# Start-up and mixer DMA issue order on the sync engine, with explicit activation-table preloads on ScalarE

A Trainium2 kernel in raw Bass, reviewed for correctness before it was run.

## The reference

~~~python
import math
import jax, jax.numpy as jnp
from jax import lax
import numpy as np
D_MODEL = 1024
BATCH = 1
SEQ = 256
DEPTH = 2
HEAD_DIM = 64
FOX_HEADS = 8
SB_HEADS = 8
DIFF_HEADS = 4
DIFF_VDIM = 2 * HEAD_DIM
FOX_WIDTH = FOX_HEADS * HEAD_DIM
SB_WIDTH = SB_HEADS * HEAD_DIM
DIFF_QK_WIDTH = DIFF_HEADS * 2 * HEAD_DIM
DIFF_V_WIDTH = DIFF_HEADS * DIFF_VDIM
BRANCH_WIDTH = 512
N_BRANCHES = 3
Q_BLOCK = 128
FFN_DIM = 3584
N_EXPERTS = 8
TOP_K = 2
RMS_EPS = 1e-6
ALIBI_MAX_BIAS = 8.0
N_DENSE = (DEPTH + 1) // 2
N_MOE = DEPTH // 2
SPLIT_SIZES = (FOX_WIDTH, FOX_WIDTH, FOX_WIDTH, FOX_HEADS,
               SB_WIDTH, SB_WIDTH, SB_WIDTH,
               DIFF_QK_WIDTH, DIFF_QK_WIDTH, DIFF_V_WIDTH,
               N_BRANCHES * D_MODEL)
IN_DIM = sum(SPLIT_SIZES)
kernel_name = 'hybrid_fox_stickbreak_diffattn_moe_block'
def rmsnorm(x, g):
    xf = x.astype(jnp.float32)
    ms = jnp.mean(xf * xf, axis=-1, keepdims=True)
    return (xf * lax.rsqrt(ms + RMS_EPS) * g.astype(jnp.float32)).astype(x.dtype)
def to_heads(t, n_heads):
    b, s, _ = t.shape
    return t.reshape(b, s, n_heads, -1).transpose(0, 2, 1, 3)
def from_heads(t):
    b, h, s, d = t.shape
    return t.transpose(0, 2, 1, 3).reshape(b, s, h * d)
def block_positions(t0, t1):
    t_idx = t0 + jnp.arange(t1 - t0)[:, None]
    s_idx = jnp.arange(t1)[None, :]
    return t_idx, s_idx
def fox_attention(q, k, v, log_f):
    seq = q.shape[2]
    cum_f = jnp.cumsum(log_f, axis=-1)
    scale = HEAD_DIM ** -0.5
    outs = []
    for blk in range(seq // Q_BLOCK):
        t0, t1 = blk * Q_BLOCK, (blk + 1) * Q_BLOCK
        t_idx, s_idx = block_positions(t0, t1)
        logits = jnp.einsum('bhtd,bhsd->bhts', q[:, :, t0:t1], k[:, :, :t1]).astype(jnp.float32) * scale
        logits = logits + cum_f[:, :, t0:t1, None] - cum_f[:, :, None, :t1]
        logits = jnp.where(s_idx <= t_idx, logits, -jnp.inf)
        p = jax.nn.softmax(logits, axis=-1)
        outs.append(jnp.einsum('bhts,bhsd->bhtd', p.astype(v.dtype), v[:, :, :t1]))
    return jnp.concatenate(outs, axis=2)
def stick_breaking_attention(q, k, v):
    seq = q.shape[2]
    scale = HEAD_DIM ** -0.5
    outs = []
    for blk in range(seq // Q_BLOCK):
        t0, t1 = blk * Q_BLOCK, (blk + 1) * Q_BLOCK
        t_idx, s_idx = block_positions(t0, t1)
        z = jnp.einsum('bhtd,bhsd->bhts', q[:, :, t0:t1], k[:, :, :t1]).astype(jnp.float32) * scale
        mask = s_idx < t_idx
        log_stay = jnp.where(mask, jax.nn.log_sigmoid(-z), 0.0)
        tail = lax.cumsum(log_stay, axis=3, reverse=True) - log_stay
        log_a = jax.nn.log_sigmoid(z) + tail
        a = jnp.where(mask, jnp.exp(log_a), 0.0)
        outs.append(jnp.einsum('bhts,bhsd->bhtd', a.astype(v.dtype), v[:, :, :t1]))
    return jnp.concatenate(outs, axis=2)
def alibi_slopes(n_heads):
    h = jnp.arange(1, n_heads + 1, dtype=jnp.float32)
    return jnp.exp2(-ALIBI_MAX_BIAS * h / n_heads)
def diff_attention(q, k, v, lam):
    seq = q.shape[2]
    scale = HEAD_DIM ** -0.5
    q1, q2 = q[..., :HEAD_DIM], q[..., HEAD_DIM:]
    k1, k2 = k[..., :HEAD_DIM], k[..., HEAD_DIM:]
    slopes = alibi_slopes(q.shape[1])[:, None, None]
    outs = []
    for blk in range(seq // Q_BLOCK):
        t0, t1 = blk * Q_BLOCK, (blk + 1) * Q_BLOCK
        t_idx, s_idx = block_positions(t0, t1)
        mask = s_idx <= t_idx
        bias = -slopes * (t_idx - s_idx).astype(jnp.float32)
        l1 = jnp.einsum('bhtd,bhsd->bhts', q1[:, :, t0:t1], k1[:, :, :t1]).astype(jnp.float32) * scale + bias
        l2 = jnp.einsum('bhtd,bhsd->bhts', q2[:, :, t0:t1], k2[:, :, :t1]).astype(jnp.float32) * scale + bias
        p1 = jax.nn.softmax(jnp.where(mask, l1, -jnp.inf), axis=-1)
        p2 = jax.nn.softmax(jnp.where(mask, l2, -jnp.inf), axis=-1)
        p = p1 - lam * p2
        outs.append(jnp.einsum('bhts,bhsd->bhtd', p.astype(v.dtype), v[:, :, :t1]))
    return jnp.concatenate(outs, axis=2)
def hybrid_mixer(h, w_in, fox_f_bias, diff_lambda, diff_subln_g, w_branch, w_out, lam_init):
    proj = h @ w_in
    offsets = np.cumsum(SPLIT_SIZES)[:-1].tolist()
    fq, fk, fv, ff, sq, sk, sv, dq, dk, dv, gl = jnp.split(proj, offsets, axis=-1)
    log_f = jax.nn.log_sigmoid(ff.astype(jnp.float32) + fox_f_bias.astype(jnp.float32)).transpose(0, 2, 1)
    o_fox = from_heads(fox_attention(to_heads(fq, FOX_HEADS), to_heads(fk, FOX_HEADS),
                                     to_heads(fv, FOX_HEADS), log_f))
    o_sb = from_heads(stick_breaking_attention(to_heads(sq, SB_HEADS), to_heads(sk, SB_HEADS),
                                               to_heads(sv, SB_HEADS)))
    dl = diff_lambda.astype(jnp.float32)
    lam = jnp.exp(jnp.sum(dl[0] * dl[1])) - jnp.exp(jnp.sum(dl[2] * dl[3])) + lam_init
    o_d = diff_attention(to_heads(dq, DIFF_HEADS), to_heads(dk, DIFF_HEADS), to_heads(dv, DIFF_HEADS), lam)
    o_diff = from_heads(rmsnorm(o_d, diff_subln_g) * (1.0 - lam_init))
    branches = jnp.stack([o_fox, o_sb, o_diff], axis=2)
    projected = jnp.einsum('bsnc,ncd->bsnd', branches, w_branch)
    gates = jax.nn.sigmoid(gl.reshape(gl.shape[0], gl.shape[1], N_BRANCHES, D_MODEL))
    merged = jnp.sum(gates * projected, axis=2)
    return merged @ w_out
def swiglu(h, w_gate, w_up, w_down):
    return (jax.nn.silu(h @ w_gate) * (h @ w_up)) @ w_down
def moe_swiglu(h, router, w_gate, w_up, w_down):
    logits = (h @ router).astype(jnp.float32)
    top_vals, top_idx = lax.top_k(logits, TOP_K)
    weights = jax.nn.softmax(top_vals, axis=-1)
    combine = jnp.sum(jax.nn.one_hot(top_idx, N_EXPERTS, dtype=jnp.float32) * weights[..., None], axis=-2)
    out = jnp.zeros_like(h)
    for e in range(N_EXPERTS):
        out = out + combine[..., e:e + 1].astype(h.dtype) * swiglu(h, w_gate[e], w_up[e], w_down[e])
    return out
def ada_modulation(c, w, b):
    mod = jax.nn.silu(c) @ w + b
    shift, scale, gate = jnp.split(mod, 3, axis=-1)
    return shift[:, None, :], scale[:, None, :], gate[:, None, :]
def setup_inputs(seed: int = 0) -> dict:
    key = jax.random.key(seed)
    ks = jax.random.split(key, 20)
    f32 = jnp.float32
    def nrm(k, shape, s):
        return jax.random.normal(k, shape, f32) * s
    return {
        'x': nrm(ks[0], (BATCH, SEQ, D_MODEL), 1.0),
        'c': nrm(ks[1], (BATCH, D_MODEL), 1.0),
        'w_ada': nrm(ks[2], (DEPTH, 2, D_MODEL, 3 * D_MODEL), D_MODEL ** -0.5),
        'b_ada': nrm(ks[3], (DEPTH, 2, 3 * D_MODEL), 0.01),
        'norm_g': 1.0 + nrm(ks[4], (DEPTH, 4, D_MODEL), 0.02),
        'w_in': nrm(ks[5], (DEPTH, D_MODEL, IN_DIM), D_MODEL ** -0.5),
        'fox_f_bias': 2.0 + nrm(ks[6], (DEPTH, FOX_HEADS), 0.5),
        'diff_lambda': nrm(ks[7], (DEPTH, 4, HEAD_DIM), 0.1),
        'diff_subln_g': 1.0 + nrm(ks[8], (DEPTH, DIFF_VDIM), 0.02),
        'w_branch': nrm(ks[9], (DEPTH, N_BRANCHES, BRANCH_WIDTH, D_MODEL), BRANCH_WIDTH ** -0.5),
        'w_out': nrm(ks[10], (DEPTH, D_MODEL, D_MODEL), D_MODEL ** -0.5),
        'ffn_w_gate': nrm(ks[11], (N_DENSE, D_MODEL, FFN_DIM), D_MODEL ** -0.5),
        'ffn_w_up': nrm(ks[12], (N_DENSE, D_MODEL, FFN_DIM), D_MODEL ** -0.5),
        'ffn_w_down': nrm(ks[13], (N_DENSE, FFN_DIM, D_MODEL), FFN_DIM ** -0.5),
        'moe_router': nrm(ks[14], (N_MOE, D_MODEL, N_EXPERTS), D_MODEL ** -0.5),
        'moe_w_gate': nrm(ks[15], (N_MOE, N_EXPERTS, D_MODEL, FFN_DIM), D_MODEL ** -0.5),
        'moe_w_up': nrm(ks[16], (N_MOE, N_EXPERTS, D_MODEL, FFN_DIM), D_MODEL ** -0.5),
        'moe_w_down': nrm(ks[17], (N_MOE, N_EXPERTS, FFN_DIM, D_MODEL), FFN_DIM ** -0.5),
    }
def reference(x, c, w_ada, b_ada, norm_g, w_in, fox_f_bias, diff_lambda, diff_subln_g,
              w_branch, w_out, ffn_w_gate, ffn_w_up, ffn_w_down,
              moe_router, moe_w_gate, moe_w_up, moe_w_down):
    for layer in range(DEPTH):
        lam_init = 0.8 - 0.6 * math.exp(-0.3 * layer)
        shift, scale, gate = ada_modulation(c, w_ada[layer, 0], b_ada[layer, 0])
        h = rmsnorm(x, norm_g[layer, 0]) * (1.0 + scale) + shift
        y = hybrid_mixer(h, w_in[layer], fox_f_bias[layer], diff_lambda[layer], diff_subln_g[layer],
                         w_branch[layer], w_out[layer], lam_init)
        x = x + gate * rmsnorm(y, norm_g[layer, 1])
        shift, scale, gate = ada_modulation(c, w_ada[layer, 1], b_ada[layer, 1])
        h = rmsnorm(x, norm_g[layer, 2]) * (1.0 + scale) + shift
        if layer % 2 == 0:
            i = layer // 2
            y = swiglu(h, ffn_w_gate[i], ffn_w_up[i], ffn_w_down[i])
        else:
            i = layer // 2
            y = moe_swiglu(h, moe_router[i], moe_w_gate[i], moe_w_up[i], moe_w_down[i])
        x = x + gate * rmsnorm(y, norm_g[layer, 3])
    return x
_drawn_inputs = setup_inputs
def setup_inputs(seed=0):
    import zlib
    import numpy as np
    out = dict(_drawn_inputs(seed))
    spreads = {}
    factors = {}
    for name, (base, spread) in spreads.items():
        noise = np.random.default_rng([zlib.crc32(name.encode()), seed]).standard_normal(out[name].shape)
        drawn = base * np.exp(spread * noise) if base else spread * noise
        out[name] = __import__('jax').numpy.asarray(drawn.astype(out[name].dtype))
    for name, factor in factors.items():
        out[name] = (out[name] * factor).astype(out[name].dtype)
    return out
~~~

## The kernel before

This version passed the check below.

Parts that the change does not touch are left out, as marked.

~~~python
import math
from contextlib import ExitStack
import concourse.bass as bass
from concourse import mybir
F32 = mybir.dt.float32
F32R = mybir.dt.float32r
I32 = mybir.dt.int32
ACT = mybir.ActivationFunctionType
ALU = mybir.AluOpType
AX = mybir.AxisListType
P = 128
D = 1024
SEQ = 256
TILES = SEQ // P
KC = D // P
HEAD = 64
NE = 8
FFN = 3584
NB = 512
UC = 2
FB = FFN // NB
HALF = D // NB
FOX, SB, DIFF = range(3)
EPS = 1e-6
MASKED = -float(2 ** 100)
FAR = -1e38
RAW = 6
SPLIT = 4
AHEAD = SPLIT - 1
ADA = 2
MIX_UNITS = 80
STEP_UNITS = 12
PASS_UNITS = STEP_UNITS * FB
MAX_OVER = 3
COLS = 1 + NE + MAX_OVER + 1
W_OFF = {}
# ... lines 37 to 41 left out
JOBS = [(kind, n, 0) for n in range(3) for kind in "qkv"]
for _n in range(3):
    for _c in range(HALF):
        JOBS += [("br", _n, _c), ("gl", _n, _c)]
JOBS += [("out", 0, 0), ("out", 0, 1)]
UNITS = []
for _j, (_kind, _n, _c) in enumerate(JOBS[:-2]):
    _k = 4 if _kind == "br" else KC
    UNITS += [(_j, c, c == 0, c + UC == _k) for c in range(0, _k, UC)]
for _lo in (0, 4):
    for _c in range(HALF):
        UNITS += [(len(JOBS) - 2 + _c, c, c == 0, c + UC == KC) for c in (_lo, _lo + UC)]
assert len(UNITS) == MIX_UNITS
JOB_END = {u[0]: i for i, u in enumerate(UNITS)}
HEADS = [(FOX, h) for h in range(8)] + [(SB, h) for h in range(8)] + [(DIFF, h) for h in range(4)]
SCORE_AT = [13, 14, 16, 17, 19, 20, 22, 23] + [26, 27, 29, 30, 32, 33, 35, 36] + [39, 42, 45, 48]
def mixer_events():
    ev = [(0, "ff"), (1, "logf"), (2, "lam"), (3, "cum"), (4, "cumT"), (4, "lam2")]
    for n in range(3):
        e = 12 * n
        ev += [(e + 3, "evac", 3 * n), (e + 7, "evac", 3 * n + 1), (e + 11, "evac", 3 * n + 2)]
        ev += [(e + 5, "qkT", n, 0, 0), (e + 6, "qkT", n, 0, 1), (e + 9, "qkT", n, 1, 0), (e + 10, "qkT", n, 1, 1)]
    for k, at in enumerate(SCORE_AT):
        late = HEADS[k][0] == DIFF
        ev += [(at, "scores", k), (at + 1, "exp", k), (at + 3 + late, "probsT", k), (at + 5 + late, "values", k)]
        if late:
            ev.append((at + 2, "combine", k))
    ev += [(29, "oT", 0, 0), (30, "oT", 0, 1), (44, "oT", 1, 0), (45, "oT", 1, 1)]
    ev += [(55, "diffnorm"), (56, "diffscale"), (58, "oT", 2, 0), (59, "oT", 2, 1)]
    for n in range(3):
        for c in range(HALF):
            ev.append((JOB_END[9 + 4 * n + 2 * c + 1], "merge", n, c))
    ev += [(69, "mergedT", 0), (75, "mergedT", 1)]
    order = {"evac": 0, "merge": 0, "values": 2, "probsT": 3, "oT": 4, "qkT": 5, "scores": 6}
    return sorted(ev, key=lambda x: (x[0], order.get(x[1], 1)))
EVENTS = mixer_events()
T_USES = [e[1:] for e in EVENTS if e[1] in ("ff", "cum", "cumT", "qkT", "probsT", "oT")]
T_AT = {key: i for i, key in enumerate(T_USES)}
NT = len(T_USES)
NH = len(HEADS)
ADA_MIX = {0: [(0, 2), (1, 0), (1, 1), (1, 2)], 1: [(2, 2), (3, 0), (3, 1), (3, 2)]}
MIX_PIECES = 4 * KC
FFN_PIECES = 2 * KC
PIECE_AT = [2 + 2 * i for i in range(MIX_PIECES)]
def region(s, part):
    return part if part < 2 else 2 + s % 2
def build(nc, x, c, w_ada, b_ada, norm_g, w_in, fox_f_bias, diff_lambda, diff_subln_g, w_branch,
          w_out, ffn_w_gate, ffn_w_up, ffn_w_down, moe_router, moe_w_gate, moe_w_up, moe_w_down, out):
    lam_init = [0.8 - 0.6 * math.exp(-0.3 * layer) for layer in range(2)]
    ctx = ExitStack()
    with ctx:
        def sb(name, shape, dt=F32, into=ctx):
            return into.enter_context(nc.sbuf_tensor(name, shape, dt))
        def sem(name):
            return ctx.enter_context(nc.semaphore(name))
        xs = sb("xs", [P, TILES, D])
        h = sb("h", [P, TILES, D])
        hT_hi = sb("hT_hi", [P, KC, SEQ], F32R)
        hT_lo = sb("hT_lo", [P, KC, SEQ], F32R)
        raw = sb("raw", [P, RAW, UC, NB])
        w_hi = sb("w_hi", [P, SPLIT, UC, NB], F32R)
        w_lo = sb("w_lo", [P, SPLIT, UC, NB], F32R)
        ada_piece = sb("ada_piece", [P, ADA, D])
        ada_sum = sb("ada_sum", [P, 4, D])
        ada_bias = sb("ada_bias", [P, D])
        mod_scale = sb("mod_scale", [P, D])
        mod_shift = sb("mod_shift", [P, D])
        mod_gate = sb("mod_gate", [P, D])
        g_pre = sb("g_pre", [P, D])
        g_post = sb("g_post", [P, D])
        c_col = sb("c_col", [P, KC])
        c_silu = sb("c_silu", [P, KC])
        ident = sb("ident", [P, P])
        ident_r = sb("ident_r", [P, P], F32R)
        ones = sb("ones", [P, P])
        tri = sb("tri", [P, P])
        tri_strict = sb("tri_strict", [P, P])
        stat = sb("stat", [P, 16])
        zero_r = sb("zero_r", [P, NB], F32R)
        c_cur = sb("c_cur", [P, 1])
        eps_col = sb("eps_col", [P, 1])
        one_col = sb("one_col", [P, 1])
        mix = ExitStack()
        values_in = sb("values_in", [P, 2, TILES, NB], into=mix)
        qkT = sb("qkT", [P, 2, 2, 4, SEQ], into=mix)
        staged = sb("staged", [P, TILES, NB], into=mix)
        oT_hi = sb("oT_hi", [P, 4, SEQ], F32R, into=mix)
# ... lines 129 to 186 left out
        ps = ctx.enter_context(nc.psum_tensor("ps", [P, 8, NB], F32))
# ... lines 188 to 193 left out
        start_landed = [sem(f"start_landed{i}") for i in range(KC)]
        start_used, x_landed, c_landed = sem("start_used"), sem("x_landed"), sem("c_landed")
        small_landed, gpre_landed, gpost_landed = sem("small_landed"), sem("gpre_landed"), sem("gpost_landed")
        router_landed, consts_ready, mixconst_ready = sem("router_landed"), sem("consts_ready"), sem("mixconst_ready")
        mask_ready, c_ready = sem("mask_ready"), sem("c_ready")
        sums_bcast, gate_ready, shift_ready, scale_ready = (
# ... lines 200 to 232 left out
        MIX_AT = [0, MIX_UNITS + PASS_UNITS]
        FFN_AT = [MIX_UNITS, 2 * MIX_UNITS + PASS_UNITS]
        PIECE0 = [0, MIX_PIECES, MIX_PIECES + FFN_PIECES]
        BIAS0 = [2, 6, 8]
        PIECES_BY_END = [MIX_PIECES, MIX_PIECES + FFN_PIECES, 2 * MIX_PIECES + FFN_PIECES,
                         2 * MIX_PIECES + FFN_PIECES]
        def place(u):
            const, step, pas = u
# ... lines 241 to 268 left out
        def ada_rows(s):
            return w_ada[s // 2, s % 2].rearrange("(p k) n -> k p n", k=KC)
        def rows_of_g(layer, k):
            return norm_g[layer, k:k + 1, :].partition_broadcast(P)
        def job_reads(layer, j):
# ... lines 274 to 278 left out
        def _(sp):
            def load_unit(u, src):
                if not (isinstance(u[1], int) and isinstance(u[2], int) and place(u) < RAW):
                    sp.wait_ge(lo_ready, place(u) - RAW + 1)
                sp.dma_start(raw[:, u[0] % RAW], src).then_inc(raw_landed[u[0] % RAW], 16)
            def load_piece(p, s, part, c0):
                if not (isinstance(p[1], int) and p[0] + p[1] < ADA):
                    sp.wait_ge(ada_used, p[1] + (p[0] - ADA + 1))
                w = ada_rows(s)
                row = w[c0] if isinstance(c0, int) else w[bass.ds(c0, 1)].rearrange("o p n -> p (o n)")
                sp.dma_start(ada_piece[:, p[0] % ADA], row[:, part * D:(part + 1) * D]
                             ).then_inc(ada_landed[p[0] % ADA], 16)
            def load_bias(k, s, part):
                if k:
                    sp.wait_ge(bias_used, k)
                sp.dma_start(ada_bias[0:1, :], b_ada[s // 2, s % 2:s % 2 + 1, part * D:(part + 1) * D]
                             ).then_inc(bias_landed, 16)
            def load_g(s):
                sp.wait_ge(scale_ready, s + 1)
                if s < 3:
                    sp.dma_start(g_pre[:], rows_of_g((s + 1) // 2, 2 * ((s + 1) % 2))).then_inc(gpre_landed, 16)
                if s:
                    sp.wait_ge(gate_ready, s)
                sp.dma_start(g_post[:], rows_of_g(s // 2, 2 * (s % 2) + 1)).then_inc(gpost_landed, 16)
            def mixer(layer):
                p = 0
                for i in range(MIX_UNITS):
                    if i == RAW:
                        if layer:
                            sp.wait_ge(unit_used, MIX_AT[1])
                        else:
                            sp.wait_ge(start_used, 2 * KC)
                        sp.dma_start(wff[:], chunks(w_in[layer])[:, :, W_OFF["ff"]:W_OFF["ff"] + 8]
                                     ).then_inc(small_landed, 16)
                        sp.dma_start(f_bias[:], fox_f_bias[layer:layer + 1, :].partition_broadcast(P)
                                     ).then_inc(small_landed, 16)
                        sp.dma_start(dl[:], diff_lambda[layer:layer + 1].partition_broadcast(P)
                                     ).then_inc(small_landed, 16)
                        sp.dma_start(subln[:], diff_subln_g[layer:layer + 1, :].partition_broadcast(P)
                                     ).then_inc(small_landed, 16)
                    if i == RAW + 4:
                        load_g(2 * layer)
                    while p < MIX_PIECES and PIECE_AT[p] <= i:
                        s, part = ADA_MIX[layer][p // KC]
                        if p % KC == 0:
                            load_bias(BIAS0[2 * layer] + p // KC, s, part)
                        load_piece((PIECE0[2 * layer] + p, 0), s, part, p % KC)
                        p += 1
                    load_unit((MIX_AT[layer] + i, 0, 0), unit_source(layer, i))
            def ffn(u0, pas, w_gate, w_up, w_down, dense):
                def wide(at, step, w, cols):
                    for k in range(4):
                        load_unit((u0 + at + k, step, pas), chunks(w)[:, UC * k:UC * (k + 1), cols])
                def down(at, step, f):
                    rows = w_down.rearrange("(f r) n -> f r n", r=NB)
                    rows = rows[f] if isinstance(f, int) else rows[bass.ds(f, 1)].rearrange("o r n -> (o r) n")
                    for k in range(4):
                        load_unit((u0 + at + k, step, pas), chunks(rows)[
                            :, UC * (k % 2):UC * (k % 2 + 1), NB * (k // 2):NB * (k // 2 + 1)])
                wide(0, 0, w_gate, slice(0, NB))
                wide(4, 0, w_up, slice(0, NB))
                if dense:
                    load_g(1)
                    for part in range(2):
                        load_bias(BIAS0[1] + part, 2, part)
                        load_piece((PIECE0[1] + part, 0), 2, part, 0)
                with sp.Fori(1, FB) as f:
                    wide(8, f - 1, w_gate, bass.ds(f * NB, NB))
                    if dense:
                        for part in range(2):
                            load_piece((PIECE0[1] + 2 + part, (f - 1) * 2), 2, part, f)
                    wide(12, f - 1, w_up, bass.ds(f * NB, NB))
                    down(16, f - 1, f - 1)
                if dense:
                    for part in range(2):
                        load_piece((PIECE0[1] + 14 + part, 0), 2, part, KC - 1)
                down(PASS_UNITS - 4, 0, FB - 1)
            def expert(w, e):
                return w[0].rearrange("e k n -> e k n")[bass.ds(e, 1)].rearrange("o k n -> (o k) n")
            sp.dma_start(c_col[:], c.rearrange("b (p k) -> p (b k)", p=P)).then_inc(c_landed, 16)
            sp.wait_ge(consts_ready, 1)
            for k in range(KC):
                if k < 2:
                    load_bias(k, 0, k)
                sp.dma_start(ada_start[:, k], ada_rows(0)[k][:, 0:2 * D].rearrange(
                    "p (a n) -> p a n", a=2)).then_inc(start_landed[k], 16)
                if k == 1:
                    sp.dma_start(xs[:], x.rearrange("b (t p) d -> p (b t) d", p=P)).then_inc(x_landed, 16)
                    sp.dma_start(g_pre[:], rows_of_g(0, 0)).then_inc(gpre_landed, 16)
            mixer(0)
            ffn(FFN_AT[0], 0, ffn_w_gate[0], ffn_w_up[0], ffn_w_down[0], True)
            mixer(1)
            sp.wait_ge(unit_used, FFN_AT[1])
            sp.dma_start(wr[:], chunks(moe_router[0])).then_inc(router_landed, 16)
            sp.wait_ge(gate_ready, 3)
            sp.dma_start(g_post[:], rows_of_g(1, 3)).then_inc(gpost_landed, 16)
            with sp.Fori(0, NE) as e:
                ffn(FFN_AT[1], e, expert(moe_w_gate, e), expert(moe_w_up, e), expert(moe_w_down, e), False)
            sp.wait_ge(passes_ready, 1)
            passes = sp.value_load(expert_i[0:1, MAX_OVER:MAX_OVER + 1], min_val=NE, max_val=NE + MAX_OVER)
            for j in range(MAX_OVER):
                with sp.If(passes > NE + j):
                    again = sp.value_load(expert_i[0:1, j:j + 1], min_val=0, max_val=NE - 1)
                    ffn(FFN_AT[1], NE + j, expert(moe_w_gate, again), expert(moe_w_up, again),
                        expert(moe_w_down, again), False)
            for t in range(TILES):
                sp.wait_ge(x_ready, 7 + t)
                sp.dma_start(out[0, t * P:(t + 1) * P, :], xs[:, t]).then_inc(stored, 16)
            sp.wait_ge(stored, 16 * TILES)
        @block.gpsimd
        def _(pool):
            own = Own(pool, pool_own)
            own(nc.gpsimd.memset(ada_bias[:], 0.0))
            own(nc.gpsimd.memset(ones[:], 1.0))
            own(nc.gpsimd.memset(eps_col[:], EPS))
            own(nc.gpsimd.memset(one_col[:], 1.0))
            own(nc.gpsimd.memset(ident[:], 0.0))
            own(nc.gpsimd.affine_select(out=ident[:], in_=ident[:], compare_op=ALU.not_equal, fill=1.0,
                                        base=0, pattern=[[-1, P]], channel_multiplier=1))
            own(nc.gpsimd.affine_select(out=tri[:], in_=ones[:], compare_op=ALU.is_ge, fill=0.0,
                                        base=0, pattern=[[1, P]], channel_multiplier=-1))
            nc.gpsimd.affine_select(out=tri_strict[:], in_=ones[:], compare_op=ALU.is_gt, fill=0.0,
                                    base=0, pattern=[[1, P]], channel_multiplier=-1).then_inc(consts_ready, 1)
            for layer in range(2):
                if layer:
                    pool.wait_ge(unit_used, MIX_AT[1])
                else:
                    pool.wait_ge(start_used, 2 * KC)
                own(nc.gpsimd.memset(zeros[:], 0.0))
                own(nc.gpsimd.memset(cum[:], 0.0))
                own(nc.gpsimd.memset(pick[:], 1.0))
# ... lines 410 to 443 left out
        def _(pe):
            mm = nc.tensor.matmul
            def unit(u, banks, stationary, c0, opens, closes):
                s = u[0] % SPLIT
                pe.wait_ge(lo_ready, place(u) + 1)
                for t, bank in enumerate(banks):
                    for k in range(UC):
                        hi, lo = stationary(t, c0 + k)
                        mm(bank, hi, w_hi[:, s, k], start=opens and k == 0, stop=False)
                        mm(bank, hi, w_lo[:, s, k], start=False, stop=False)
                        last = mm(bank, lo, w_hi[:, s, k], start=False, stop=closes and k == UC - 1)
                return last.then_inc(unit_used, 1)
            def of(hi, lo):
# ... lines 457 to 468 left out
            def norm(s):
                if s == 0:
                    pe.wait_ge(consts_ready, 1)
                    pe.wait_ge(start_used, 2 * KC)
                bcast_sum(0, 4)
# ... lines 474 to 487 left out
            def mixer(layer):
# ... lines 489 to 602 left out
                def values(k):
# ... lines 604 to 606 left out
                    if k:
                        pe.wait_ge(o_ready, heads0 + k)
                    if branch == FOX and k == 0:
                        pe.wait_ge(job_read, job_reads(layer, 2))
                    if branch == SB and k == 8:
                        pe.wait_ge(job_read, job_reads(layer, 5))
                    if branch == DIFF and k == 16:
                        pe.wait_ge(job_read, job_reads(layer, 8))
                    width, at = (P, (k % 2) * 2 * P) if branch == DIFF else (HEAD, (k % 4) * P)
# ... lines 616 to 622 left out
                for i, (j, c0, opens, closes) in enumerate(UNITS):
                    kind, n, col = JOBS[j]
                    if opens:
# ... lines 626 to 631 left out
                        if kind == "br":
                            pe.wait_ge(t_read, uses0 + T_AT[("oT", n, 1)] + 1)
                    if kind == "out" and opens:
                        pe.wait_ge(mT_ready, 2 * layer + 1)
                    if kind == "out" and c0 == 4:
                        pe.wait_ge(mT_ready, 2 * layer + 2)
                    if kind == "br" or (kind == "out" and c0 < 4):
                        sta, first = of(oT_hi, oT_lo), c0
                    elif kind == "out":
# ... lines 641 to 644 left out
                    unit((MIX_AT[layer] + i, 0, 0), [ps[:, b0], ps[:, b0 + 1]], sta, first, opens, closes)
                    while ev and ev[0][0] == i:
                        event(ev.pop(0))
            def ffn(u0, pas, g0, dense):
# ... lines 649 to 660 left out
                def down(at, step, closes=False):
                    for c in range(HALF):
                        for k in range(2):
                            last = unit((u0 + at + 2 * c + k, step, pas), downs[c], act_sta, UC * k, False,
                                        closes and k == 1)
                    return last
                def turn(f):
# ... lines 668 to 673 left out
                wide(0, 0, gates)
                if not (isinstance(pas, int) and pas == 0 and g0 == 0):
                    pe.wait_ge(aT_ready, steps(0))
                wide(4, 0, ups)
# ... lines 678 to 727 left out
                o = ps[:, 0, t * NE:(t + 1) * NE]
                for k in range(KC):
                    hi, lo = of(hT_hi, hT_lo)(t, k)
                    mm(o, hi, wr_hi[:, k], start=k == 0, stop=False)
                    mm(o, hi, wr_lo[:, k], start=False, stop=False)
                    last = mm(o, lo, wr_hi[:, k], start=False, stop=k == KC - 1)
            last.then_inc(router_done, 1)
            pe.wait_ge(sel_ready, 1)
            chosen = [route[:, 1, t] for t in range(TILES)]
            mm(ps[:, 1, 0:NE], tri_strict[:], chosen[0], start=True, stop=True)
            mm(ps[:, 1, NE:2 * NE], ones[:], chosen[0], start=True, stop=False)
            mm(ps[:, 1, NE:2 * NE], tri_strict[:], chosen[1], start=False, stop=True)
            mm(ps[:, 1, 2 * NE:3 * NE], ones[:], chosen[0], start=True, stop=False)
            mm(ps[:, 1, 2 * NE:3 * NE], ones[:], chosen[1], start=False, stop=True).then_inc(count_done, 1)
            pe.wait_ge(passes_ready, 1)
            for c in range(HALF):
                last = mm(ps[:, c], zero_r[:, 0:P], zero_r[:], start=True, stop=True)
            last.then_inc(yexp_zero, 1)
            gather(0)
            passes = pe.value_load(expert_i[0:1, MAX_OVER:MAX_OVER + 1], min_val=NE, max_val=NE + MAX_OVER)
            with pe.Fori(0, passes) as pas:
                pe.wait_ge(xg_ready, pas + 1)
                ffn(FFN_AT[1], pas, FB, False)
            pe.wait_ge(xg_ready, passes + 1)
            scatter(passes)
            pe.wait_ge(summed, passes * 2 + 2)
            close(3)
        @block.scalar
        def _(act):
            own = Own(act, act_own)
            go = nc.scalar.activation
            def split(u):
                const, step, pas = u
                act.wait_ge(raw_landed[const % RAW], landings(u))
                if not (isinstance(step, int) and isinstance(pas, int) and place(u) < SPLIT):
                    act.wait_ge(unit_used, place(u) - SPLIT + 1)
                go(w_hi[:, const % SPLIT], raw[:, const % RAW], ACT.Copy).then_inc(hi_ready, 1)
            done = [0]
            def split_to(n):
                while done[0] < n:
                    split((done[0], 0, 0))
                    done[0] += 1
            def rstd(col, n, width, src, junk):
                own(go(junk, src, ACT.Square, accum_out=stat[:, col:col + 1]))
                own(go(stat[:, col + 4:col + 5], stat[:, col:col + 1], ACT.Ln, bias=eps_col[:, 0:1], scale=1.0 / width))
                go(stat[:, col + 8:col + 9], stat[:, col + 4:col + 5], ACT.Exp, scale=-0.5).then_inc(rstd_ready, 1)
            def close(s):
                for t in range(TILES):
                    y = y_banks(t) if s < 3 else half_rows(y_acc[:, t])
                    own(go(half_rows(h[:, t]), y, ACT.Square, accum_out=stat[:, t:t + 1]))
                own(go(stat[:, 4:6], stat[:, 0:2], ACT.Ln, bias=eps_col[:, 0:1], scale=1.0 / D))
                go(stat[:, 8:10], stat[:, 4:6], ACT.Exp, scale=-0.5).then_inc(rstd_ready, 2)
            def norm(s):
                act.wait_ge(sums_bcast, 1 + 3 * s)
                go(half_rows(mod_shift), ps[:, 4:6], ACT.Copy).then_inc(shift_ready, 1)
                for t in range(TILES):
                    if s:
                        act.wait_ge(x_ready, 2 * (s - 1) + t + 1)
                    elif t == 0:
                        act.wait_ge(x_landed, 16)
                    rstd(2 + t, 0, D, xs[:, t], h[:, t])
                for t in range(TILES):
                    act.wait_ge(hT_filled, 2 * s + t + 1)
                    go(by_tile(hT_hi)[:, t], ps[:, 4 + 2 * t:6 + 2 * t].rearrange("p a (c k) -> p (a c) k", k=P),
                       ACT.Copy).then_inc(hT_half, 1)
            def mixer(layer):
                heads0, uses0 = NH * layer, NT * layer
                base = MIX_AT[layer]
                def job_wait(j):
                    act.wait_ge(unit_used, base + JOB_END[j] + 1)
                def event(e):
                    what = e[1]
                    if what == "logf":
                        act.wait_ge(fpre_ready, layer + 1)
                        own(go(fgate[:, 1], fgate[:, 0], ACT.Abs))
                        own(go(fgate[:, 1], fgate[:, 1], ACT.Exp, scale=-1.0))
                        go(fgate[:, 2], fgate[:, 1], ACT.Ln, bias=one_col[:, 0:1]).then_inc(fsoft_ready, 1)
                    elif what == "lam":
                        act.wait_ge(lam_a, layer + 1)
                        go(lam[:, 2:4], lam[:, 0:2], ACT.Exp).then_inc(lam_b, 1)
                    elif what == "cumT":
                        act.wait_ge(t_filled, uses0 + T_AT[e[1:]] + 1)
                        go(cumT[:], psT[:, 0:SEQ], ACT.Copy).then_inc(t_read, 1)
                    elif what == "evac":
                        j = e[2]
# ... lines 813 to 820 left out
                    elif what == "qkT":
                        _, _, n, qk, t = e
                        act.wait_ge(t_filled, uses0 + T_AT[e[1:]] + 1)
                        go(qkT[:, n % 2, qk, :, t * P:(t + 1) * P], psT.rearrange("p (c k) -> p c k", k=P),
                           ACT.Copy).then_inc(t_read, 1)
                    elif what == "scores" and HEADS[e[2]][0] == SB:
                        k = e[2]
                        act.wait_ge(scores_done, heads0 + k + 1)
# ... lines 829 to 886 left out
                go(mask_r[:], maskf.rearrange("p (m k) -> p m k", m=2), ACT.Copy).then_inc(mask_ready, 1)
                limit = base + MIX_UNITS + (AHEAD if layer == 0 else 0)
                for e in EVENTS:
                    split_to(min(base + e[0] + 1 + AHEAD, limit))
                    event(e)
                split_to(limit)
            def ffn(u0, pas, g0, dense):
                n = TILES if dense else 1
                gates = ps[:, 4:4 + n]
                ups = ps[:, 6:8] if dense else ps[:, 5:6]
                def steps(f):
                    return pas * FB + g0 + f
                def silu(f, at, step):
                    act.wait_ge(unit_used, place((u0 + at, step, pas)))
                    if not (isinstance(f, int) and dense):
                        act.wait_ge(act_done, steps(f))
                    go(gate_s[:, 0:n], gates, ACT.Silu).then_inc(silu_done, 1)
                def turned(f):
                    act.wait_ge(aT_filled, steps(f) + 1)
                    for t in range(n):
                        last = go(by_tile(aT_hi, 0, 4)[:, t], ups[:, t].rearrange("p (c k) -> p c k", k=P), ACT.Copy)
                    last.then_inc(aT_half, 1)
                def splits(at, step, k):
                    for i in range(k):
                        split((u0 + at + i, step, pas))
                if not dense:
                    splits(0, 0, AHEAD)
                    act.wait_ge(unit_used, place((u0, 0, pas)))
                    go(half_rows(y_exp), ps[:, 0:2], ACT.Copy).then_inc(yexp_copied, 1)
                splits(3, 0, 4)
                silu(0, 4, 0)
                splits(7, 0, 4)
                if not dense:
                    act.wait_ge(cols_filled, pas + 1)
                    go(pick_cols[:], ps[:, 0, 0:SEQ], ACT.Copy).then_inc(cols_ready, 1)
                turned(0)
                with act.Fori(1, FB) as f:
                    splits(11, f - 1, 4)
                    silu(f, 12, f - 1)
                    splits(15, f - 1, 8)
                    turned(f)
                splits(PASS_UNITS - 1, 0, 1)
                if not dense:
                    act.wait_ge(gathered, pas + 2)
                    go(by_chunk(xg_hi), ps[:, 6:8], ACT.Copy).then_inc(xg_half, 1)
            act.wait_ge(c_landed, 16)
            go(c_silu[:], c_col[:], ACT.Silu).then_inc(c_ready, 1)
            act.wait_ge(consts_ready, 1)
            go(ident_r[:], ident[:], ACT.Copy).then_inc(idr_ready, 1)
            norm(0)
            mixer(0)
            act.wait_ge(unit_used, MIX_UNITS)
            close(0)
            norm(1)
            ffn(FFN_AT[0], 0, 0, True)
            done[0] = FFN_AT[0] + PASS_UNITS
            split_to(MIX_AT[1] + AHEAD)
            act.wait_ge(unit_used, MIX_AT[1])
            close(1)
            norm(2)
            mixer(1)
            act.wait_ge(unit_used, FFN_AT[1])
            close(2)
            norm(3)
            act.wait_ge(router_landed, 16)
            go(wr_hi[:], wr[:], ACT.Copy).then_inc(wr_half, 1)
            act.wait_ge(wdiff_ready, 1)
            go(rs[:, 5], rs[:, 4], ACT.Exp).then_inc(wexp_ready, 1)
            act.wait_ge(moeconst_ready, 1)
            go(pick_cols[:], zero_r[:, 0:SEQ].bitcast(F32), ACT.Copy).then_inc(cols_ready, 1)
            act.wait_ge(gathered, 1)
            go(by_chunk(xg_hi), ps[:, 6:8], ACT.Copy).then_inc(xg_half, 1)
            act.wait_ge(yexp_zero, 1)
            act.wait_ge(passes_ready, 1)
            passes = act.value_load(expert_i[0:1, MAX_OVER:MAX_OVER + 1], min_val=NE, max_val=NE + MAX_OVER)
            with act.Fori(0, passes) as pas:
                ffn(FFN_AT[1], pas, FB, False)
            act.wait_ge(unit_used, passes * PASS_UNITS + FFN_AT[1])
            go(half_rows(y_exp), ps[:, 0:2], ACT.Copy).then_inc(yexp_copied, 1)
            act.wait_ge(summed, passes * 2 + 2)
            close(3)
        @block.vector
        def _(dve):
            own = Own(dve, dve_own)
            tt, ts, stt = nc.vector.tensor_tensor, nc.vector.tensor_scalar, nc.vector.scalar_tensor_tensor
            copy = nc.vector.tensor_copy
            reduce = nc.vector.tensor_reduce
            def split(u):
                dve.wait_ge(hi_ready, place(u) + 1)
                tt(w_lo[:, u[0] % SPLIT], raw[:, u[0] % RAW], w_hi[:, u[0] % SPLIT].bitcast(F32), ALU.subtract
                   ).then_inc(lo_ready, 1)
            done = [0]
            def split_to(n):
                while done[0] < n:
                    split((done[0], 0, 0))
                    done[0] += 1
            def piece(p, s, part, c0, bias=None):
                dve.wait_ge(ada_landed[p[0] % ADA], p[1] * (16 // ADA) + 16 * (p[0] // ADA + 1))
                if not (isinstance(p[1], int) and p[0] == 0):
                    dve.wait_ge(ada_used, p[1] + p[0])
                total = ada_sum[:, region(s, part)]
                if bias is not None:
                    dve.wait_ge(bias_landed, 16 * (bias + 1))
                w = ada_piece[:, p[0] % ADA]
                col = c_silu[:, c0:c0 + 1] if isinstance(c0, int) else c_cur[:, 0:1]
                ins = stt(total, w, col, total if bias is None else ada_bias[:], ALU.mult, ALU.add)
                ins.then_inc(ada_used, 1)
                if bias is not None:
                    dve.wait_ge(ada_used, p[0] + 1)
                    dve.sem_inc(bias_used, 1)
            def close(s):
                dve.wait_ge(sums_bcast, 3 + 3 * s)
                dve.wait_ge(gpost_landed, 16 * (s + 1))
                tt(half_rows(mod_gate), ps[:, 6:8], half_rows(g_post), ALU.mult).then_inc(gate_ready, 1)
                dve.wait_ge(gate_ready, s + 1)
                dve.wait_ge(rstd_ready, 4 + 4 * s)
                for t in range(TILES):
                    y = y_banks(t) if s < 3 else half_rows(y_acc[:, t])
                    own(stt(half_rows(h[:, t]), y, stat[:, 8 + t:9 + t], half_rows(mod_gate), ALU.mult, ALU.mult))
                    tt(xs[:, t], xs[:, t], h[:, t], ALU.add).then_inc(x_ready, 1)
            def norm(s):
                dve.wait_ge(sums_bcast, 2 + 3 * s)
                dve.wait_ge(gpre_landed, 16 * (s + 1))
                stt(half_rows(mod_scale), ps[:, 6:8], 1.0, half_rows(g_pre), ALU.add, ALU.mult).then_inc(scale_ready, 1)
                dve.wait_ge(scale_ready, s + 1)
                dve.wait_ge(shift_ready, s + 1)
                for t in range(TILES):
                    dve.wait_ge(rstd_ready, 4 * s + t + 1)
                    own(stt(h[:, t], xs[:, t], stat[:, 10 + t:11 + t], mod_scale[:], ALU.mult, ALU.mult))
                    tt(h[:, t], h[:, t], mod_shift[:], ALU.add).then_inc(h_ready, 1)
                for t in range(TILES):
# ... lines 1018 to 1020 left out
            def mixer(layer):
# ... lines 1022 to 1138 left out
                tt(wff_lo[:], wff[:], wff_hi[:].bitcast(F32), ALU.subtract).then_inc(wff_ready, 1)
                limit = base + MIX_UNITS + (AHEAD if layer == 0 else 0)
                p = 0
                for i in range(MIX_UNITS):
                    split_to(min(base + i + 1 + AHEAD, limit))
                    for e in EVENTS:
                        if e[0] == i:
                            event(e)
                    while p < MIX_PIECES and PIECE_AT[p] <= i:
                        s, part = ADA_MIX[layer][p // KC]
                        piece((PIECE0[2 * layer] + p, 0), s, part, p % KC,
                              BIAS0[2 * layer] + p // KC if p % KC == 0 else None)
                        p += 1
            def ffn(u0, pas, g0, dense):
# ... lines 1153 to 1169 left out
                if not dense:
                    splits(0, 0, AHEAD)
                splits(3, 0, 4)
                if dense:
# ... lines 1174 to 1278 left out
            done[0] = FFN_AT[0] + PASS_UNITS
            split_to(MIX_AT[1] + AHEAD)
            close(1)
            norm(2)
# ... lines 1283 to 1298 left out
_INS = ["x", "c", "w_ada", "b_ada", "norm_g", "w_in", "fox_f_bias", "diff_lambda", "diff_subln_g", "w_branch",
        "w_out", "ffn_w_gate", "ffn_w_up", "ffn_w_down", "moe_router", "moe_w_gate", "moe_w_up", "moe_w_down"]
_OUTS = [((1, SEQ, D), "float32")]
def kernel(**inputs):
# ... lines 1303 to 1308 left out
    for name in _INS:
        a = _np.ascontiguousarray(inputs[name])
        arrays[f"in_{name}_dram"] = a
        args.append(nc.dram_tensor(f"in_{name}_dram", a.shape, _mybir.dt.from_np(a.dtype), kind="ExternalInput").ap())
    for i, (shape, dtype) in enumerate(_OUTS):
        dt = _mybir.dt.from_np(_np.dtype(dtype))
        args.append(nc.dram_tensor(f"out_{i}_dram", shape, dt, kind="ExternalOutput").ap())
# ... lines 1316 to 1319 left out
~~~

## The change

The change shortens stalls at start-up and in the mixers. The first modulation weight rows are sent before the wait for the constants, and `xs` and `g_pre` move behind all the start rows because they are needed later. In the mixers each modulation piece is issued `PIECE_LEAD` units later, so it no longer takes DMA time from weight units that are needed sooner. ScalarE loads the table set that holds both exp and ln before it waits for the next normalisation, so that the load runs during the wait.

~~~diff
--- before.py
+++ after.py
@@ -82,8 +82,9 @@
 ADA_MIX = {0: [(0, 2), (1, 0), (1, 1), (1, 2)], 1: [(2, 2), (3, 0), (3, 1), (3, 2)]}
 MIX_PIECES = 4 * KC
 FFN_PIECES = 2 * KC
 PIECE_AT = [2 + 2 * i for i in range(MIX_PIECES)]
+PIECE_LEAD = AHEAD + 2
 def region(s, part):
     return part if part < 2 else 2 + s % 2
 def build(nc, x, c, w_ada, b_ada, norm_g, w_in, fox_f_bias, diff_lambda, diff_subln_g, w_branch,
           w_out, ffn_w_gate, ffn_w_up, ffn_w_down, moe_router, moe_w_gate, moe_w_up, moe_w_down, out):
@@ -317,9 +318,9 @@
                         sp.dma_start(subln[:], diff_subln_g[layer:layer + 1, :].partition_broadcast(P)
                                      ).then_inc(small_landed, 16)
                     if i == RAW + 4:
                         load_g(2 * layer)
-                    while p < MIX_PIECES and PIECE_AT[p] <= i:
+                    while p < MIX_PIECES and PIECE_AT[p] + PIECE_LEAD <= i:
                         s, part = ADA_MIX[layer][p // KC]
                         if p % KC == 0:
                             load_bias(BIAS0[2 * layer] + p // KC, s, part)
                         load_piece((PIECE0[2 * layer] + p, 0), s, part, p % KC)
@@ -355,17 +356,17 @@
                 down(PASS_UNITS - 4, 0, FB - 1)
             def expert(w, e):
                 return w[0].rearrange("e k n -> e k n")[bass.ds(e, 1)].rearrange("o k n -> (o k) n")
             sp.dma_start(c_col[:], c.rearrange("b (p k) -> p (b k)", p=P)).then_inc(c_landed, 16)
-            sp.wait_ge(consts_ready, 1)
             for k in range(KC):
-                if k < 2:
-                    load_bias(k, 0, k)
                 sp.dma_start(ada_start[:, k], ada_rows(0)[k][:, 0:2 * D].rearrange(
                     "p (a n) -> p a n", a=2)).then_inc(start_landed[k], 16)
-                if k == 1:
-                    sp.dma_start(xs[:], x.rearrange("b (t p) d -> p (b t) d", p=P)).then_inc(x_landed, 16)
-                    sp.dma_start(g_pre[:], rows_of_g(0, 0)).then_inc(gpre_landed, 16)
+                if k < 2:
+                    if k == 0:
+                        sp.wait_ge(consts_ready, 1)
+                    load_bias(k, 0, k)
+            sp.dma_start(xs[:], x.rearrange("b (t p) d -> p (b t) d", p=P)).then_inc(x_landed, 16)
+            sp.dma_start(g_pre[:], rows_of_g(0, 0)).then_inc(gpre_landed, 16)
             mixer(0)
             ffn(FFN_AT[0], 0, ffn_w_gate[0], ffn_w_up[0], ffn_w_down[0], True)
             mixer(1)
             sp.wait_ge(unit_used, FFN_AT[1])
@@ -766,8 +767,10 @@
             def split_to(n):
                 while done[0] < n:
                     split((done[0], 0, 0))
                     done[0] += 1
+            def use_exp_ln():
+                nc.scalar.preload_act_table_set("natural_log_exp_and_others")
             def rstd(col, n, width, src, junk):
                 own(go(junk, src, ACT.Square, accum_out=stat[:, col:col + 1]))
                 own(go(stat[:, col + 4:col + 5], stat[:, col:col + 1], ACT.Ln, bias=eps_col[:, 0:1], scale=1.0 / width))
                 go(stat[:, col + 8:col + 9], stat[:, col + 4:col + 5], ACT.Exp, scale=-0.5).then_inc(rstd_ready, 1)
@@ -932,20 +935,24 @@
             act.wait_ge(c_landed, 16)
             go(c_silu[:], c_col[:], ACT.Silu).then_inc(c_ready, 1)
             act.wait_ge(consts_ready, 1)
             go(ident_r[:], ident[:], ACT.Copy).then_inc(idr_ready, 1)
+            use_exp_ln()
             norm(0)
             mixer(0)
+            use_exp_ln()
             act.wait_ge(unit_used, MIX_UNITS)
             close(0)
             norm(1)
             ffn(FFN_AT[0], 0, 0, True)
             done[0] = FFN_AT[0] + PASS_UNITS
             split_to(MIX_AT[1] + AHEAD)
+            use_exp_ln()
             act.wait_ge(unit_used, MIX_AT[1])
             close(1)
             norm(2)
             mixer(1)
+            use_exp_ln()
             act.wait_ge(unit_used, FFN_AT[1])
             close(2)
             norm(3)
             act.wait_ge(router_landed, 16)
@@ -960,8 +967,9 @@
             act.wait_ge(passes_ready, 1)
             passes = act.value_load(expert_i[0:1, MAX_OVER:MAX_OVER + 1], min_val=NE, max_val=NE + MAX_OVER)
             with act.Fori(0, passes) as pas:
                 ffn(FFN_AT[1], pas, FB, False)
+            use_exp_ln()
             act.wait_ge(unit_used, passes * PASS_UNITS + FFN_AT[1])
             go(half_rows(y_exp), ps[:, 0:2], ACT.Copy).then_inc(yexp_copied, 1)
             act.wait_ge(summed, passes * 2 + 2)
             close(3)
~~~

## The check

The check is the build for the chip, then a run in the instruction-level simulator with its race detector on. The run must end, and the outputs must be finite and agree with the reference within bounds. The ways it can end:

A. it passes
B. a data race: two accesses to the same memory (SBUF, PSUM or DRAM) that nothing orders, a PSUM bank conflict among them
C. a semaphore race: a wait that different increments can meet, or an increment or clear that is not ordered with a wait and can change what the wait sees
D. deadlock or hang: instructions wait on each other for ever, whether the build finds the cycle, the simulator stops, or the run times out
E. NaN or inf turns up in an output or on the way
F. wrong values: finite, but they differ from the reference by more than the check allows
G. a read of memory that was never written or still holds another tile's data, or an access out of bounds
H. the build refuses the kernel: no space, an operand or instruction that the hardware rules do not allow, or a check of the builder such as low-precision accumulation
I. the chip stops the program with an error

## The review, before the run

**Late pieces, deadlock.** This is the largest change in ordering. VectorE consumes piece p in trip i = 2 + 2p, after `split_to(min(base + i + 1 + AHEAD, limit))`. SP now issues that piece in trip i + 5, so it must first load units up to i + 4. Unit i + 4 waits for `lo_ready` of base + i - 1. VectorE has already split up to unit i + 3, so `lo_ready` reaches base + i + 4. Those splits need only raw units up to i + 3, which SP sends before the piece. There is no cycle.

Piece p waits for `ada_used` at p - 1, meaning piece p - 2 is used, and VectorE did that in trip i - 4. Piece p + 2 can hold SP at trip i + 9 until piece p is used. VectorE then needs at most unit i + 3, so the margin is larger than before.

**Piece count.** `PIECE_AT` ends at 64, and 64 + 5 = 69 is below `MIX_UNITS` = 80. All 32 pieces of each mixer are still issued before the next FFN's pieces. Slot parity and the `ada_landed` targets do not move. At most one DMA is in flight per slot semaphore, as before.

**Other SP waits now ahead of the first piece.** Trip 6 waits for `start_used` at 16, or `unit_used` at `MIX_AT[1]`. Trip 10 waits in `load_g` for `scale_ready` and, in layer 1, `gate_ready` at 2. All come from work that precedes VectorE's mixer loop, so a VectorE waiting on a piece cannot be what they wait for.

**Order lost in layer 1.** SP used to pass `ada_used` at 48 in trip 4, before the `wff`, `f_bias`, `dl` and `subln` loads of trip 6. That wait now comes later. The loads still follow `sp.wait_ge(unit_used, MIX_AT[1])` and the `lo_ready` waits. Pieces touch `ada_piece`, `ada_sum` and `ada_bias`, which are permanent buffers. TensorE waits for `aT_ready` before the last unit, and that unit's `unit_used` increment covers its own reads of FFN scratch. The omitted allocation lines leave a little doubt here.

**Bias row.** `load_bias(0, 0, 0)` still follows `sp.wait_ge(consts_ready, 1)`, so the pool memset of `ada_bias` stays ordered before the DMA into row 0. `load_bias(1, ...)` still waits for `bias_used` at 1. VectorE can supply it from start row 0, bias 0 and `c_silu`, all issued earlier. Later bias loads keep `bias_used` at k, so `bias_landed` has one DMA in flight.

**Start rows.** Only `ada_start[:, 0]` now precedes the constants wait. The pool's early writes go to `ada_bias`, `ones`, `eps_col`, `one_col`, `ident`, `tri` and `tri_strict`, all separate permanent tensors. The pool's mixer memsets wait for `start_used` at 16. TensorE and ScalarE take `consts_ready` themselves, and VectorE's read of `ada_bias` is covered by `bias_landed`.

**`xs` and `g_pre`.** ScalarE waits for `x_landed` before its first Square, and VectorE reaches `xs` through `rstd_ready`. `g_pre` has `gpre_landed` at 16. The modulation sums need neither tensor, so moving both DMAs after the loop cannot block the loop.

**Table preload.** The Trainium skill (ScalarE: Activation LUTs) lists `natural_log_exp_and_others` as holding both exp and ln, with copy and abs present in every set. Square is not listed there by name, but the build places a load before any activation that needs one. That also covers `Silu` after a preload. The five calls sit outside every loop and touch no tensor or semaphore, so the counts on `rstd_ready`, `hi_ready` and the rest are unchanged. A preload in the wrong place costs time only, provided that insertion pass respects it.

**Numerics, shapes, space.** No arithmetic, access pattern, dtype or allocation changes. Accumulation order in `ada_sum` is set by VectorE, whose loop is untouched.

The least trusted place is `nc.scalar.preload_act_table_set(...)`. The builder call is new in this kernel, and nothing visible shows its signature or how the build treats it.

Chances: A 0.85, B 0.03, C 0.01, D 0.03, E 0.01, F 0.02, G 0.01, H 0.03, I 0.01.

Forecast: A.

## The result

The version passed the check.

## Which parts matter

Each of these was run through the same check:

- the change without its part at lines 321 to 321 (from `while p < MIX_PIECES and PIECE_AT[p] <= i:`) of the kernel before: passed the check

## Why

**Late pieces against the unit ring.** VectorE uses piece p in trip i = 2 + 2p, after `split_to(min(base + i + 1 + AHEAD, limit))`. With `AHEAD` = 3, it has split units through i + 3, so `lo_ready` has reached base + i + 4 by the time it waits for the piece.

SP issues the piece in trip i + `PIECE_LEAD` = i + 5, with unit i + 4 as the last unit before it. That unit waits for `lo_ready` at `place(u) - RAW + 1` = base + i - 1. The value is already there, with five to spare.

A lead of 10 would need exactly base + i + 4. A lead of 11 would need base + i + 5. In code order, SP's wait for unit i + 10 would come before the piece's DMA, and VectorE's wait for the piece in trip i would come before the next split. SP would wait for that split while VectorE waited for the piece (not run).

**Slot reuse.** Piece p waits for `ada_used` at p - 1, which VectorE reaches in trip i - 4. Piece p + 2 can hold SP in trip i + 9, when units through i + 8 have been issued, while VectorE's trip i needs only units through i + 3. The last piece is issued in trip 64 + 5 = 69, below `MIX_UNITS` = 80. A lead of 16 or more would leave the `while` loop short of 32 pieces (not run).

The run with the old condition at line 321 and the rest of the change kept also passed. So the lead is not needed for correctness, and the other parts do not depend on it.

**Bias row and constants.** Row 0 of the weights now precedes `sp.wait_ge(consts_ready, 1)`. It writes `ada_start[:, 0]`, while the pool's work before `consts_ready` writes `ada_bias`, `ones` and the other permanent constants. The DMA into `ada_bias[0:1, :]` still follows that wait, which covers the pool's `memset(ada_bias[:], 0.0)`. With k = 0, `load_bias` has no wait of its own, so with the wait placed after it the DMA would race with the memset (not run).

**`xs` and `g_pre`.** Both are issued after the start rows and before `mixer(0)`. ScalarE guards the first read of `xs` with `act.wait_ge(x_landed, 16)`, and VectorE guards `g_pre` with `gpre_landed`. The first reload of `g_pre` waits for `scale_ready`, which the reading instruction increments.

Moving `xs` behind `mixer(0)` would break it. In SP's order, unit 6's wait for `lo_ready` at 1 would precede the `xs` DMA. In ScalarE's order, `x_landed` in `norm(0)` precedes the first split in `mixer(0)`. ScalarE would wait for SP's DMA, and SP for a split that needs ScalarE (not run).

**Table preload.** The five `use_exp_ln()` calls stand outside the loops, carry no `then_inc`, and name no tensor. The build accepted them and the values agreed.

**What stays open.** No timing is shown, so the gain from the lead, the reordered start or the preloads is not established. No run left out the start-up reorder or the preloads alone. The VectorE lines that use the start rows are left out above. Whether the build keeps, moves or duplicates table loads around the preloads is not shown.

## On a chip

The Trainium skill (ScalarE activation tables: per-element evaluation and per-set limits) says that a function missing from the active set gives garbage with no error. Nothing shown says whether the simulator models which set is active, so the pass does not show that the right set is active on a chip; that rests on the build's insertion pass. Nothing shown measures whether the new DMA order saves time there.

## The review in hindsight

The review forecast A correctly. The step that decided it is the trip count: "Unit i + 4 waits for `lo_ready` of base + i - 1. VectorE has already split up to unit i + 3, so `lo_ready` reaches base + i + 4." It set SP's wait beside VectorE's state when blocked on the piece, then closed the reverse direction through `ada_used`.

It also checked that the last piece falls at 69, that `load_bias(0, 0, 0)` stays behind `consts_ready`, and that both moved loads keep their guards.

One incomplete remark is "so the margin is larger than before". That holds for the `ada_used` wait, where units issued run to i + 8 instead of i + 3. The slack on the unit ring shrank at the same time: the old issue in trip i needed base + i - 6, and the new one needs base + i - 1. The review worked out the new value without stating that loss or the largest lead that the unit ring allows, 10. Its heading "Other SP waits now ahead of the first piece" is also inexact: the first piece goes out in trip 7, so the wait in trip 10 is ahead of the third piece, not the first. Neither slip affected the forecast.

It named the preload as least trusted and kept a small chance for H. The build accepted the call.

## What to carry to other kernels

When a DMA is issued later in a queue that also feeds a ring, write down which ring loads now precede it, the semaphore value each needs, and the value the consumer has reached when it stops for that DMA. Check the reverse direction too, and check that the last delayed item still falls inside the loop. When a load moves ahead of a start-up wait, separate the loads whose destination an initialiser writes from those it does not touch. The former must stay behind the wait; for the latter, check whether the wait orders anything else that uses their destination.
